# A change to a kernel

A Trainium2 kernel in raw Bass. Each change is traced through the code before it is run; then its result is given, and at the end why.

## The inputs

From the reference program:

~~~python
D_MODEL = 2048
BATCH = 1
SEQ = 512
DEPTH = 1
DEC_BATCH = 1
DEC_SEQ = 64
PAST_LEN = 512
CHUNK = 64
HEAD_DIM = 64
N_HEADS_A = D_MODEL // (2 * HEAD_DIM)
N_KV_A = max(1, N_HEADS_A // 8)
Q_PER_KV = N_HEADS_A // N_KV_A
N_HEADS_B = D_MODEL // (2 * HEAD_DIM)
WINDOW = 128
WIN_CHUNKS = WINDOW // CHUNK
ROPE_THETA = 10000.0
D_FF = 4 * D_MODEL
D_PLE = 256
Q_BLOCK = 128
LN_EPS = 1e-5
ATTN_SCALE = HEAD_DIM ** -0.5
D_A = N_HEADS_A * HEAD_DIM
D_KV_A = N_KV_A * HEAD_DIM
D_B = N_HEADS_B * HEAD_DIM
D_MIX = D_A + D_B
D_IN = D_A + 2 * D_KV_A + 3 * D_B + N_HEADS_B
SPLITS = (D_A, D_A + D_KV_A, D_A + 2 * D_KV_A, D_A + 2 * D_KV_A + D_B,
          D_A + 2 * D_KV_A + 2 * D_B, D_A + 2 * D_KV_A + 3 * D_B)
DEEPNORM_ALPHA = (2.0 * DEPTH) ** 0.25
DEEPNORM_BETA = (8.0 * DEPTH) ** -0.25
kernel_name = "hybrid_swa_sink_fox_stream_step"
_drawn_inputs = setup_inputs
def setup_inputs(seed: int = 0) -> dict:
    key = jax.random.key(seed)
    ks = jax.random.split(key, 24)
    n = jax.random.normal
    f32 = jnp.float32
    swa_len = min(WINDOW, PAST_LEN)
    return {
        "x_prompt": n(ks[0], (BATCH, SEQ, D_MODEL), f32),
        "x_sample": n(ks[1], (DEC_BATCH, DEC_SEQ, D_MODEL), f32),
        "p_prompt": n(ks[2], (DEPTH, BATCH, SEQ, D_PLE), f32),
        "p_sample": n(ks[3], (DEPTH, DEC_BATCH, DEC_SEQ, D_PLE), f32),
        "cache_swa_k": n(ks[4], (DEPTH, DEC_BATCH, swa_len, N_KV_A, HEAD_DIM), f32),
        "cache_swa_v": n(ks[5], (DEPTH, DEC_BATCH, swa_len, N_KV_A, HEAD_DIM), f32),
        "cache_fox_k": n(ks[6], (DEPTH, DEC_BATCH, PAST_LEN, N_HEADS_B, HEAD_DIM), f32),
        "cache_fox_v": n(ks[7], (DEPTH, DEC_BATCH, PAST_LEN, N_HEADS_B, HEAD_DIM), f32),
        "cache_fox_logf": jax.nn.log_sigmoid(3.0 + n(ks[8], (DEPTH, DEC_BATCH, PAST_LEN, N_HEADS_B), f32)),
        "ln0_g": 1.0 + 0.02 * n(ks[9], (D_MODEL,), f32),
        "ln0_b": 0.02 * n(ks[10], (D_MODEL,), f32),
        "w_in": n(ks[11], (DEPTH, D_MODEL, D_IN), f32) * D_MODEL ** -0.5,
        "b_f": 3.0 + 0.5 * n(ks[12], (DEPTH, N_HEADS_B), f32),
        "sinks": n(ks[13], (DEPTH, N_HEADS_A), f32),
        "w_o": n(ks[14], (DEPTH, D_MIX, D_MODEL), f32) * (D_MIX ** -0.5 * DEEPNORM_BETA),
        "ln1_g": 1.0 + 0.02 * n(ks[15], (DEPTH, D_MODEL), f32),
        "ln1_b": 0.02 * n(ks[16], (DEPTH, D_MODEL), f32),
        "w_up": n(ks[17], (DEPTH, D_MODEL, D_FF), f32) * D_MODEL ** -0.5,
        "w_down": n(ks[18], (DEPTH, D_FF, D_MODEL), f32) * (D_FF ** -0.5 * DEEPNORM_BETA),
        "ln2_g": 1.0 + 0.02 * n(ks[19], (DEPTH, D_MODEL), f32),
        "ln2_b": 0.02 * n(ks[20], (DEPTH, D_MODEL), f32),
        "w_pg": n(ks[21], (DEPTH, D_MODEL, D_MODEL), f32) * D_MODEL ** -0.5,
        "b_pg": 0.02 * n(ks[22], (DEPTH, D_MODEL), f32),
        "w_pe": n(ks[23], (DEPTH, D_PLE, D_MODEL), f32) * D_PLE ** -0.5,
    }
def setup_inputs(seed=0):
    import zlib
    import numpy as np
    out = dict(_drawn_inputs(seed))
    spreads = {}
    factors = {'cache_fox_logf': 64.0,
     'ln0_g': 2.766,
     'sinks': 44.536,
     'ln1_g': 2.931,
     'ln1_b': 3.098,
     'ln2_g': 9.548,
     'ln2_b': 9.408,
     'b_pg': 64.0,
     'cache_fox_k': 3.13,
     'cache_fox_v': 4.035,
     'ln0_b': 4.527}
    for name, (base, spread) in spreads.items():
        noise = np.random.default_rng([zlib.crc32(name.encode()), seed]).standard_normal(out[name].shape)
        drawn = base * np.exp(spread * noise) if base else spread * noise
        out[name] = __import__('jax').numpy.asarray(drawn.astype(out[name].dtype))
    for name, factor in factors.items():
        out[name] = (out[name] * factor).astype(out[name].dtype)
    return out
~~~

## The kernel

This version passes the check below. Parts that the changes do not touch are left out, as marked.

~~~python
import concourse.bass as bass
from concourse import mybir
from contextlib import ExitStack
D = 2048
PROMPT, SAMPLE = 512, 64
TOK = PROMPT + SAMPLE
HALF = TOK // 2
KT = D // 128
PAST = 512
WIN = 128
PAD = 16
PAIRS = 8
# ... lines 13 to 17 left out
RING = 4
U_KV = 0
U_QA = U_KV + 6
U_FOX = U_QA + 2 * PAIRS
U_O = U_FOX + 6 * PAIRS
U_MLP = U_O + 2 * KT
U_PE = U_MLP + 12
U_PG = U_PE + 4
# ... lines 26 to 31 left out
T_MLP = T_O + KT
T_PE = T_MLP + 6
# ... lines 34 to 52 left out
def ring_slot(u):
    return u % RING if u < U_PE else (u + 3) % RING
# ... lines 55 to 64 left out
def sums_needed(n, s):
    if edge(n) or n == UPS:
        return {P5: 1, P6: 2, P3: 3, P7: 4}.get(s, 0)
    return {P5: 1, P6: 2, P7: 3, P3: 4}.get(s, 0)
STEPS = 9
SLOTS = STEPS + 5
SWA_FIRST = 15
SWA_SLOTS = {c: c - SWA_FIRST for c in range(SWA_FIRST, SWA_FIRST + SLOTS + 1)}
SPLIT_AT = (11, 13)
# ... lines 74 to 79 stand in the diff
F_SUM = F_G + TOK
F_ALL = TOK + PAST
F_HI = F_X
F_LO = F_HI + F_ALL
F_NHI = F_LO + F_ALL
# ... lines 85 to 95 left out
def lin(const, i, step):
    return const if i is None else i * step + const
# ... lines 98 to 104 left out
    def wait(self, back=0):
# ... lines 106 to 111 left out
class Ahead:
    def __init__(self, split):
        self.split, self.next, self.limit = split, 0, U_PE
    def upto(self, u, i=None, du=0):
        while self.next <= min(u, self.limit - 1):
            self.split(self.next, i, du)
            self.next += 1
# ... lines 119 to 121 left out
    if isinstance(kt, int):
        return tensor[:, kt, :]
    return tensor[:, bass.ds(kt, 1), :].rearrange("p o t -> p (o t)")
def halves(ap):
    return ap.rearrange("p (a b) -> p a b", a=2)
def freed(n):
    return n % 2, n // 2 + 2
LEAD = 8
ROWS_0 = ((0, 128), (128, 128), (256, 128), (384, 128), (512, 64))
ROWS_1 = ((0, 128), (128, 128), (256, 32), (288, 128), (416, 128), (544, 32))
LN_PARTS = ((0, ROWS_0, 0, 3), (0, ROWS_0, 3, 5), (1, ROWS_1, 0, 3), (1, ROWS_1, 3, 6), (2, ROWS_0, 0, 5))
def ln_tokens(p):
    L, rows, a, b = LN_PARTS[p]
    return rows[a][0], rows[b - 1][0] + rows[b - 1][1]
def half_order():
    return [(c, 0) for c in range(LEAD)] + [(c, 1) for c in range(LEAD)] + [(c, None) for c in range(LEAD, KT)]
def half_unit(u, c, h):
    if h == 0:
        return u + min(1 + c // 2, 3)
    return u + 1 + c // 2 if h is None else u + 4 if c == LEAD - 2 else u
def tokens_of(h):
    return slice(0, TOK) if h is None else slice(HALF * h, HALF * h + HALF)
def step_of(s):
    return (s % 2, s // 2)
def span(kind, j):
    head, qt = step_of(j)
    if kind == "swa":
        if qt == 4:
            return SINK_S, 1 + SAMPLE + WIN
        keys = 128 if qt == 0 else 256
        return 512 * (j % 2) + (SINK_A if head == 0 else SINK_B - keys), 1 + keys
    return (512 * (j % 2), 128 * (qt + 1)) if qt < 4 else (0, PAST + SAMPLE)
# ... lines 154 to 157 left out
def build(nc, t):
# ... lines 159 to 162 left out
    with outer:
        def sb(name, shape, dt=f32, scope=outer):
            return scope.enter_context(nc.sbuf_tensor(name, shape, dt))
# ... lines 166 to 173 left out
        lnv = sb("lnv", [128, 6, 6])
        sb("pad", [128, PAD])
        ring = ExitStack()
        w_raw = sb("w_raw", [128, RING, 1024], f32, ring)
        w_hi = sb("w_hi", [128, RING, 1024], f32r, ring)
# ... lines 179 to 188 stand in the diff
        stage_r = sb("stage_r", [128, 7, HALF], f32r, spare)
        spare.close()
        ring.close()
        raw = [[sb(f"raw0_{q}", [128, 1024]) for q in range(4)], [None] * 4]
        o_hi, o_lo = [None] * 3, [None] * 3
        for part, o in (("hi", o_hi), ("lo", o_lo)):
            o[2] = sb(f"o_{part}2", [128, 1024], f32r)
            raw[1][0 if part == "hi" else 1] = sb("raw1_0" if part == "hi" else "raw1_1", [128, 1024])
            o[0] = sb(f"o_{part}0", [128, 1024], f32r)
# ... lines 198 to 204 left out
        x_hi = sb("x_hi", [128, KT, TOK], f32r, lower)
        x_lo = sb("x_lo", [128, KT, TOK], f32r, lower)
# ... lines 207 to 210 left out
        tri_f = sb("tri_f", [128, 128], f32, early)
        tri_s = sb("tri_s", [128, SAMPLE], f32r, early)
        swa = ExitStack()
        sums = sb("sums", [128, 2, TOK], f32, swa)
        S1, S2 = sums[:, 0, :], sums[:, 1, :]
        swa.close()
        sq1 = sb("sq1", [128, 2, Q_COLS], f32r, swa)
        sqs = sb("sqs", [128, 2 * SAMPLE], f32r, swa)
        sq2 = sb("sq2", [128, 2, TOK], f32r, swa)
        sinks = sb("sinks", [128, 2 * PAIRS], f32, swa)
# ... lines 221 to 226 stand in the diff
        bst0 = sb("bst0", [128, 5, 24], f32, swa)
        bf = sb("bf", [16, 1], f32, swa)
        z_t = sb("z_t", [128, TOK], f32, swa)
        rot = sb("rot", [128, TOK], f32, swa)
        rot2 = sb("rot2", [128, TOK], f32, swa)
        k_rot = sb("k_rot", [128, TOK], f32, swa)
# ... lines 233 to 235 left out
        swa.close()
        fox = ExitStack()
        fq1 = sb("fq1", [128, 2, Q_COLS], f32r, fox)
        fq2 = sb("fq2", [128, 2, Q_COLS], f32r, fox)
        fqs1 = sb("fqs1", [128, 2 * SAMPLE], f32r, fox)
# ... lines 241 to 246 stand in the diff
        k_t = sb("k_t", [128, TOK], f32, fox)
        c_t = sb("c_t", [128, PAST], f32, fox)
        fk2 = sb("fk2", [128, 2, TOK], f32r, fox)
        fc2 = sb("fc2", [128, 2, PAST], f32r, fox)
        fox.close()
# ... lines 252 to 256 left out
        c_blk = sb("c_blk", [128, 4, HALF], f32, mlp)
# ... lines 258 to 284 left out
        misc = outer.enter_context(nc.psum_tensor("misc", [128, 2048], f32))
        scores_ps, turn_ps, out_ps = misc[:, 0:1024], misc[:, 1024:1536], misc[:, 1536:2048]
# ... lines 287 to 301 left out
        def tile_ps(n):
            return misc_halves(IN_MISC[n]) if n in IN_MISC else tiles_ps[n % 2][:, :, 0:HALF]
# ... lines 304 to 306 left out
        w_landed = [sem(f"w_landed{k}") for k in range(RING)]
        w_hi_done = sem("w_hi_done")
        w_split = sem("w_split")
        units_begun = sem("units_begun")
        tile_done = sem("tile_done")
# ... lines 312 to 320 left out
        x_hi_done, x_ready = sem("x_hi_done"), sem("x_ready")
# ... lines 322 to 339 left out
        turn_out = sem("turn_out")
        weighed = sem("weighed")
# ... lines 342 to 367 left out
        def wait_freed(eng, n, i=None, dn=0):
            k, count = freed(n)
            eng.wait_ge(tile_free[k], lin(count, i, dn // 2))
# ... lines 371 to 411 left out
        def _(sp):
# ... lines 413 to 417 left out
            def fetch(u, s):
                sp.wait_ge(w_split, u + 1)
# ... lines 420 to 442 left out
            sp.wait_ge(w_split, RING + U_PE)
            for q in range(4):
                quadrant(0, q)
            sp.wait_ge(tile_done, T_MLP + 6)
# ... lines 447 to 457 left out
            for u in range(U_PE, UNITS):
                if u < U_PE + 4:
                    sp.wait_ge(op_ready, place(BATCHES - 1, {0: P3, 1: P3, 2: P7, 3: P4}[ring_slot(u)]) + 1)
# ... lines 461 to 463 left out
                sp.wait_ge(w_split, u + 1)
                sp.dma_start(w_raw[:, ring_slot(u), :], t["w"][u + STREAMED:u + STREAMED + 1].rearrange("o p c -> p (o c)"))\
                    .then_inc(w_landed[ring_slot(u)], 16)
        @block.tensor
        def _(pe):
            def products(dst, hi, lo, xh, xl, first, last, begin=False, parts=(0, 1)):
                ins = None
                for a, (w, x) in enumerate(((hi, xh), (hi, xl), (lo, xh))):
                    for h in parts:
                        ins = nc.tensor.matmul(dst[:, h, :], w, x[:, h * HALF:(h + 1) * HALF],
                                               start=first and a == 0, stop=last and a == 2)
                        if begin and a == 0 and h == parts[0]:
                            ins.then_inc(units_begun, 1)
                return ins
            def tile(n, u, i=None, dn=0, du=0, x_gen=None, between=None, c0=0, free=None):
                wait_freed(pe, n - 2 if free is None else free, i, dn)
                for c in range(KT):
                    if between:
                        between(c0 + c)
                    if c % 8 == 0:
                        pe.wait_ge(w_split, lin(RING + u + c // 8 + 1, i, du))
                    if x_gen is not None:
                        pe.wait_ge(x_ready, 2 + KT * x_gen + c + 1)
                    slot = ring_slot(u + c // 8)
# ... lines 488 to 490 left out
                ins.then_inc(tile_done, 1)
            def half_tile(n, u):
                wait_freed(pe, n - 2)
                for h in range(2):
                    for c in range(KT):
                        if c % 8 == 0 and h == 0:
                            pe.wait_ge(w_split, RING + u + c // 8 + 1)
                        slot = ring_slot(u + c // 8)
                        cut = slice(128 * (c % 8), 128 * (c % 8) + 128)
                        ins = products(tile_ps(n), w_hi[:, slot, cut], w_lo[:, slot, cut], x_hi[:, c, :], x_lo[:, c, :],
                                       c == 0, c == KT - 1, begin=(h, c) in ((0, 0), (1, 8)), parts=(h,))
                    ins.then_inc((half_done, tile_done)[h], 1)
            def half_quad(n, u, L, x_gen, widths=(128,) * 4, between=None):
                if n:
                    wait_freed(pe, n - 2)
                    wait_freed(pe, n - 1)
                for c, h in half_order():
                    if between:
                        between(c, h)
                    if c % 2 == 0 and h != 1:
                        pe.wait_ge(w_split, RING + u + c // 2 + 1)
                    if h == 0:
                        pe.wait_ge(half_ready, LEAD * L + c + 1)
                    else:
                        pe.wait_ge(x_ready, 2 + KT * x_gen + c + 1)
                    slot = ring_slot(u + c // 2)
                    begin = c == 0 if h == 0 else c % 2 == 0 and c > 0
                    for j, width in enumerate(widths):
                        at = 512 * (c % 2) + 128 * j
                        ins = products(tile_ps(n + j)[0:width], w_hi[:, slot, at:at + width], w_lo[:, slot, at:at + width],
                                       x_hi[:, c, :], x_lo[:, c, :], c == 0, c == KT - 1, begin=begin and j == 0,
                                       parts=(0, 1) if h is None else (h,))
                        if c == KT - 1:
                            ins.then_inc(tile_done, 1)
            def quad(n, u, x_gen, widths=(128,) * 4):
                if n:
                    wait_freed(pe, n - 2)
                    wait_freed(pe, n - 1)
                for c in range(KT):
                    if c % 2 == 0:
                        pe.wait_ge(w_split, RING + u + c // 2 + 1)
                    pe.wait_ge(x_ready, 2 + KT * x_gen + c + 1)
                    slot = ring_slot(u + c // 2)
                    for j, width in enumerate(widths):
                        at = 512 * (c % 2) + 128 * j
                        ins = products(tile_ps(n + j)[0:width], w_hi[:, slot, at:at + width], w_lo[:, slot, at:at + width],
                                       x_hi[:, c, :], x_lo[:, c, :], c == 0, c == KT - 1, begin=c % 2 == 0 and j == 0)
                        if c == KT - 1:
                            ins.then_inc(tile_done, 1)
            def block_product(dst, hi, lo, bh, bl, first, last):
                for a, (w, b) in enumerate(((hi, bh), (hi, bl), (lo, bh))):
                    ins = nc.tensor.matmul(dst, w, b, start=first and a == 0, stop=last and a == 2, skip_group_check=True)
                return ins
            def up_operand(s, k):
                if s in TEMP:
                    return t_r[:, k, TEMP[s], 0, :], t_r[:, k, TEMP[s], 1, :]
                kt, cut = {P1: (k, slice(0, HALF)), P2: (8 + k, slice(0, HALF)), P3: (8 + k, slice(HALF, TOK))}[s]
                return x_hi[:, kt, cut], x_lo[:, kt, cut]
# ... lines 549 to 591 left out
            def product(g):
                n, s = batch_of(g)
                dst, slot = bank_of(n, s), g % 3
# ... lines 595 to 662 left out
            def attend(kind, j, pair, i=None, dp=0):
                g0, dg = STEPS * pair, STEPS * dp
                q1, k1, k2 = (sq1, sk1, sk2) if kind == "swa" else (fq1, fk1, fk2)
                p, pt = (s_p, s_pt) if kind == "swa" else (f_p, f_pt)
                if j < STEPS:
                    head, qt = step_of(j)
# ... lines 669 to 674 left out
                    pe.wait_ge(exp_done, lin(g0 + j + (2 if both or j == 0 else 1), i, dg))
# ... lines 676 to 717 left out
                if 3 <= j <= STEPS + 2:
                    s = j - 3
                    head, qt = step_of(s)
                    pe.wait_ge(normed, lin(g0 + s + 1, i, dg))
                    pe.wait_ge(turn_out, lin(g0 + s + 1, i, dg))
                    if qt == 4 and i is not None:
                        settle(pe)
                    cols_ = key_cols(kind, qt, head)
                    if qt == 4 and kind == "fox":
                        pe.wait_ge(exp_done, lin(g0 + STEPS + 2, i, dg))
                    for k, col in enumerate(cols_):
                        if qt < 4:
                            ins = nc.tensor.transpose(turn_ps[:, 128 * k:128 * k + 128], p[:, s % 4, col:col + 128], ident[:, :])
                        else:
                            keys = sample_keys(kind, k)
# ... lines 733 to 741 stand in the diff
                    if qt == 4 and kind == "fox":
                        pe.wait_ge(cv_landed, lin(16 * (pair - PAIRS) + 16, i, 16 * dp))
                    dst = out_ps[:, 128 * qt:128 * qt + 128] if qt < 4 else scores_ps[:, OUT_S:1024]
                    vals = value_tiles(kind, qt)
                    for k, (vt, at) in enumerate(vals):
# ... lines 747 to 754 stand in the diff
                                ins.then_inc(weighed, 1)
            def key_cols(kind, qt, head):
                if kind == "swa":
                    first = 1 - head
                    return [first] if qt == 0 else [first, first + 128] if qt < 4 else [1, 1 + SAMPLE]
                return [128 * k for k in range(qt + 1)]
            def sample_keys(kind, k):
                return SAMPLE if k == (0 if kind == "swa" else 4) else 128
            def value_tiles(kind, qt):
# ... lines 764 to 807 left out
            def fox_between(c, q, i=None, dp=0, slots=FOX_SLOTS):
                pair = PAIRS + q
                if c == 2:
                    wait_freed(pe, T_FOX + 3 * q, i, 3 * dp)
                    pe.wait_ge(exp_done, lin(STEPS * pair + 2, i, STEPS * dp))
# ... lines 813 to 832 left out
            def duo(c, j):
                if c % 4 == 0 and j == 0:
                    pe.wait_ge(w_split, RING + U_O + c // 4 + 1)
                pe.wait_ge(x_ready, 2 + KT + c + 1)
                slot = ring_slot(U_O + c // 4)
# ... lines 838 to 840 left out
                if c == KT - 1:
                    ins.then_inc(tile_done, 1)
# ... lines 843 to 874 left out
            for u in range(4):
                slot = ring_slot(U_PE + u)
                pe.wait_ge(w_split, RING + U_PE + u + 1)
                for j in range(4):
# ... lines 879 to 885 left out
                    ins.then_inc(tile_done, 1)
# ... lines 887 to 898 left out
        def _(act):
            def copy(out, in_, scale=1.0, func=ACT.Copy):
                return nc.scalar.activation(out, in_, func, scale=scale)
            def split(u, i, du):
                act.wait_ge(w_landed[ring_slot(u)], lin(16 * ring_turn(u), i, 4 * du))
# ... lines 904 to 906 left out
                copy(w_hi[:, ring_slot(u), :], w_raw[:, ring_slot(u), :]).then_inc(w_hi_done, 1)
# ... lines 908 to 922 left out
            def ln_apply_halves(L, u, between):
                for c, h in half_order():
# ... lines 925 to 927 left out
                    half, at = h == 0, tokens_of(h)
                    act.wait_ge(half_mul if half else ln_mul, (LEAD if half else KT) * L + c + 1)
                    g, b = 2 * L * KT + c, (2 * L + 1) * KT + c
                    nc.scalar.activation(acc[:, c, at], acc[:, c, at], ACT.Identity, bias=cols[:, b:b + 1],
                                         scale=cols[:, g:g + 1]).then_inc(half_h if half else ln_h, 1)
                    act.wait_ge(half_h if half else ln_h, (LEAD if half else KT) * L + c + 1)
                    copy(x_hi[:, c, at], acc[:, c, at]).then_inc(half_hi if half else x_hi_done, 1)
                    if L == 0 and half:
                        ahead.upto(u + min(1 + c // 2, 3))
            def ln_apply(L, gen, u, first=0, last=KT):
                for c in range(first, last):
                    if c % 2 == 0:
                        ahead.upto(u + 1 + c // 2)
                    act.wait_ge(ln_mul, KT * L + c + 1)
                    g, b = 2 * L * KT + c, (2 * L + 1) * KT + c
                    nc.scalar.activation(acc[:, c, :], acc[:, c, :], ACT.Identity, bias=cols[:, b:b + 1],
                                         scale=cols[:, g:g + 1]).then_inc(ln_h, 1)
                    act.wait_ge(ln_h, KT * L + c + 1)
                    copy(x_hi[:, c, :], acc[:, c, :]).then_inc(x_hi_done, 1)
            def attend(kind, j, pair, i=None, dp=0):
                g0, dg = STEPS * pair, STEPS * dp
                p, pt = (s_p, s_pt) if kind == "swa" else (f_p, f_pt)
                if 3 <= j <= STEPS + 2:
# ... lines 951 to 961 stand in the diff
                    act.wait_ge(negmax, lin(g0 + j + 1, i, dg))
                    act.wait_ge(turned, lin(g0 + 2 + max(0, j - 3), i, dg))
                    at, width = span(kind, j)
                    s = j % 3
                    nc.scalar.activation(p[:, j % 4, 0:width], scores_ps[:, at:at + width], ACT.Exp,
                                         bias=stat[:, s, 0:1], scale=1.0, accum_out=stat[:, s, 1:2]).then_inc(exp_done, 1)
                if j in (12, 14):
                    act.wait_ge(weighed, lin(g0 + 2 + (8 if j == 12 else STEPS), i, dg))
# ... lines 970 to 973 left out
                    else:
                        copy(dst[:, PROMPT:TOK], scores_ps[:, OUT_S:1024]).then_inc(out_free, 1)
                        if kind == "swa" and (i is not None or pair < PAIRS - 1):
                            sinks_in(pair + 1, i, dp)
            def sinks_in(pair, i=None, dp=0):
# ... lines 979 to 981 left out
                copy(scores_ps[64:128, SINK_S:SINK_S + 1], sink_col(pair, 1, i, dp)[64:128]).then_inc(sinks_set, 1)
# ... lines 983 to 1005 left out
            copy(tri_r[:, :], tri_f[:, :]).then_inc(masks, 1)
            copy(tri_s[0:64, :], tri_f[0:64, 0:64]).then_inc(masks, 1)
            copy(tri_s[64:128, :], tri_f[64:128, 64:128]).then_inc(masks, 1)
# ... lines 1009 to 1011 left out
            window(sk1, ck_t, (CACHE_COL, CACHE_COL + WIN))
            act.wait_ge(tile_done, 1)
            copy(halves(z_t[:, :]), tile_ps(T_KV)).then_inc(z_ready, 1)
            act.wait_ge(tile_done, 2)
            copy(halves(va_t[:, :]), tile_ps(T_KV + 1)).then_inc(va_out, 1)
            ahead.upto(U_KV + 9)
            def query_tile(att, i=None, dp=0):
                act.wait_ge(tile_done, lin(T_QA + att + 1, i, dp))
                act.wait_ge(turned_z, lin(5 * att + 5, i, 5 * dp))
                copy(halves(z_t[:, :]), tile_ps(T_QA + att)).then_inc(z_ready, 1)
            query_tile(0)
            act.wait_ge(rot_ready, 1)
            window(sk1, k_rot, (0, TOK))
            act.wait_ge(f_arg, 1)
            nc.scalar.activation(f_tmp[:, F_E:F_E + TOK], f_tmp[:, F_X:F_X + TOK], ACT.Exp, scale=-1.0).then_inc(f_exp, 1)
            act.wait_ge(va_turned, 1)
            copy(sv[:, 0:4, :], scores_ps[:, 0:512].rearrange("p (a b) -> p a b", a=4)).then_inc(sv_ready, 1)
            copy(sv[0:64, 4, :], scores_ps[0:64, 512:640]).then_inc(sv_ready, 1)
            act.wait_ge(sv_ready, 2)
            sinks_in(0)
            ahead.upto(U_QA + 5)
# ... lines 1033 to 1040 left out
            def swa_part(c, att, i=None, dp=0):
# ... lines 1042 to 1045 left out
                if c == QUERY_HI_AT and att:
                    act.wait_ge(rot_ready, lin(att + 2, i, dp))
                    act.wait_ge(scored, lin(STEPS * att, i, STEPS * dp))
                    window(sq1, rot, (0, TOK))
                if c == SAMPLE_SPLIT_AT:
                    act.wait_ge(zeroed_p, ZERO_SWA)
                    act.wait_ge(op_dve, lin(OP_KV + 2 * att + 2, i, 2 * dp))
                    copy(sqs[:, SAMPLE:2 * SAMPLE], sq1[:, 1, PROMPT:TOK]).then_inc(q_sample, 1)
# ... lines 1054 to 1073 left out
            def fox_queries(att, i=None, dp=0):
                act.wait_ge(tile_done, lin(T_FOX + 3 * att + 3, i, 3 * dp))
# ... lines 1076 to 1078 left out
            def fox_values(att, i=None, dp=0):
                act.wait_ge(v_turned, lin(att + 1, i, dp))
                copy(fv[:, 0:4, :], scores_ps[:, 0:512].rearrange("p (a b) -> p a b", a=4)).then_inc(fv_ready, 1)
                copy(fv[0:64, 4, :], scores_ps[0:64, 512:640]).then_inc(fv_ready, 1)
            def fox_sample(att, i=None, dp=0):
# ... lines 1084 to 1088 left out
                copy(fqs2[:, SAMPLE:2 * SAMPLE], fq2[:, 1, PROMPT:TOK]).then_inc(q_sample, 1)
            def operand_high(c):
                if c < 8:
                    act.wait_ge(units_begun, 3 + U_O)
                else:
                    act.wait_ge(tile_done, T_O)
                act.wait_ge(out_free, 1 + 2 * (c + 1))
                copy(x_hi[:, c, :], acc[:, c, :]).then_inc(x_hi_done, 1)
            def fox_pair(q, att, i=None, dp=0):
                for c in range(3 * KT):
# ... lines 1099 to 1114 left out
                    if q is not None:
                        if c == 17:
                            act.wait_ge(tile_done, lin(T_FOX + 3 * q + 1, i, 3 * dp))
                            if q:
                                act.wait_ge(v_out, lin(16 * q, i, 16 * dp))
                            copy(halves(v_t[:, :]), tile_ps(T_FOX + 3 * q)).then_inc(tile_free[(T_FOX + 3 * q) % 2], 1)
                        if c == 33:
                            act.wait_ge(tile_done, lin(T_FOX + 3 * q + 2, i, 3 * dp))
# ... lines 1123 to 1203 left out
            def hidden_tile(v, j, blk):
                if j == 0 and v < 2:
                    act.wait_ge(temp_made, 32 if v else 8)
                    act.wait_ge(h_saved[2 + v], 16)
                if j == 0 and v == 2:
                    act.wait_ge(square_done, 1)
                n = T_MLP + 2 * v + j
                act.wait_ge(tile_done, n + 1)
                for h in range(2):
                    k = (1, 0)[h] if j == 0 else 2 + h
                    ins = nc.scalar.activation(blk[:, k, :], tile_ps(n)[:, h, :], ACT.Relu)
                ins.then_inc(tile_free[n % 2], 1)
                if j == 1:
                    wait_freed(act, n)
                    wait_freed(act, n - 1)
                    act.sem_inc(relu_done, 1)
# ... lines 1220 to 1224 left out
            def operands_hi(v):
# ... lines 1226 to 1241 left out
                if v == 1:
                    act.wait_ge(tile_done, T_MLP + 6)
                else:
                    act.wait_ge(hid_saved, 32 * v)
                copy(staging(x_hi), f_blk[:, 1:8, :]).then_inc(f_hi_done, 1)
# ... lines 1247 to 1281 left out
                    hidden(n - 1)
                if n == UPS and k == 1:
                    squares(FF_PAIRS - 1, hidden_blk(n - 1))
                if n == UPS and k == 6:
                    operands_hi(FF_PAIRS - 1)
            temps_hi(0)
            temps_hi(1)
            ahead.upto(U_MLP + 9)
            temps_hi(2)
            temps_hi(3)
            ahead.upto(U_MLP + 10)
            hidden_tile(0, 0, c_blk)
            hidden_tile(0, 1, c_blk)
            temps_hi(4)
            ahead.upto(U_MLP + 11)
            temps_hi(5)
            squares(0, c_blk)
            temps_hi(6)
            temps_hi(7)
            operands_hi(0)
            hidden_tile(1, 0, c_two)
            hidden_tile(1, 1, c_two)
            hidden_tile(2, 0, c_blk)
# ... lines 1305 to 1319 left out
            ahead.upto(U_PE + 3)
            for n in range(T_PE, T_PE + KT):
                ahead.upto(U_PE + (n - T_PE) // 4 + 2)
                act.wait_ge(tile_done, n + 1)
                copy(halves(pe_out(n - T_PE)), tile_ps(n)).then_inc(tile_free[n % 2], 1)
                if n == T_PE + 10:
                    ln_root(4)
                if n == T_PE + 11:
                    ln_mean(4)
                if n >= T_PE + 12:
                    ln_apply(2, 3, U_PG, n - T_PE - 12, n - T_PE - 11)
            ln_apply(2, 3, U_PG, 4)
            def gate_tile(n, u):
                kt = n - T_PG
                ahead.upto(u + 3)
                act.wait_ge(tile_done, n + 1)
                if kt >= 2:
                    act.wait_ge(gated, kt - 1)
                nc.scalar.activation(halves(ln2_rows[:, n % 2, :]), tile_ps(n), ACT.Sigmoid,
                                     bias=cols[:, 6 * KT + kt:6 * KT + kt + 1]).then_inc(tile_free[n % 2], 1)
            ahead.upto(U_PG + 9)
            for j in range(KT):
                gate_tile(T_PG + j, U_PG + 2 * j)
        @block.vector
        def _(dve):
            chain = Chain(dve, ch_dve)
            V = nc.vector
            def split(u, i, du):
                dve.wait_ge(w_hi_done, lin(u + 1, i, du))
                V.tensor_tensor(w_lo[:, ring_slot(u), :], w_raw[:, ring_slot(u), :], w_hi[:, ring_slot(u), :], ALU.subtract)\
                    .then_inc(w_split, 1)
# ... lines 1351 to 1412 left out
            def ln_apply_halves(L, gen, u, between):
                order = half_order()
                lag = 2 if L else 1
                for m in range(len(order) + lag):
                    if m < len(order):
                        c, h = order[m]
                        half, at = h == 0, tokens_of(h)
                        between(c, h)
                        dve.wait_ge(ln_mu, 2 * L + (1 if half else 2))
                        chain.add(V.tensor_tensor(acc[:, c, at], acc[:, c, at], MEANS[L][:, at], ALU.subtract))
                        chain.wait()
                        V.tensor_tensor(acc[:, c, at], acc[:, c, at], ROOTS[L][:, at], ALU.mult).then_inc(half_mul if half else ln_mul, 1)
                    if m >= lag:
                        c, h = order[m - lag]
                        half, at = h == 0, tokens_of(h)
# ... lines 1428 to 1431 left out
                        dve.wait_ge(half_hi if half else x_hi_done, (LEAD * L if half else KT * gen) + c + 1)
                        V.tensor_tensor(x_lo[:, c, at], acc[:, c, at], x_hi[:, c, at], ALU.subtract).then_inc(half_ready if half else x_ready, 1)
            def ln_apply(L, gen, u):
                dve.wait_ge(ln_mu, 2 * L + 1)
                for c in range(KT + 2):
                    if c < KT:
                        chain.add(V.tensor_tensor(acc[:, c, :], acc[:, c, :], MEANS[L], ALU.subtract))
                        chain.wait()
                        V.tensor_tensor(acc[:, c, :], acc[:, c, :], ROOTS[L], ALU.mult).then_inc(ln_mul, 1)
                    if c >= 2:
                        k = c - 2
                        if k % 2 == 0:
                            ahead.upto(u + 1 + k // 2)
                        dve.wait_ge(x_hi_done, KT * gen + k + 1)
                        V.tensor_tensor(x_lo[:, k, :], acc[:, k, :], x_hi[:, k, :], ALU.subtract).then_inc(x_ready, 1)
            def attend(kind, j, pair, i=None, dp=0):
                g0, dg = STEPS * pair, STEPS * dp
                p = s_p if kind == "swa" else f_p
                if j < STEPS:
                    dve.wait_ge(scored, lin(g0 + j + 1, i, dg))
                    at, width = span(kind, j)
                    V.reduce_max(stat[:, j % 3, 0:1], scores_ps[:, at:at + width], AX, negate=True).then_inc(negmax, 1)
                if 1 <= j <= STEPS:
                    s = (j - 1) % 3
                    dve.wait_ge(exp_done, lin(g0 + j + 2, i, dg))
                    at, width = span(kind, j - 1)
# ... lines 1458 to 1462 left out
            dve.sem_inc(w_split, RING)
            dve.sem_inc(tile_free[0], 2)
            dve.sem_inc(tile_free[1], 2)
            dve.sem_inc(x_ready, 2)
# ... lines 1467 to 1490 left out
            def lows(pairs, count, i=None, dc=0):
                for (dst, src, hi, scale), k in zip(pairs, range(len(pairs))):
                    dve.wait_ge(op_act, lin(count + k + 1, i, dc))
                    ins = V.scalar_tensor_tensor(dst, src, scale, hi, ALU.mult, ALU.subtract).then_inc(op_dve, 1)
                return ins
# ... lines 1496 to 1498 left out
            def turn(r, part, i=None, dr=0):
                out = rot if r else k_rot
                if part == 0:
                    dve.wait_ge(z_ready, lin(r + 1, i, dr))
                    if r:
                        dve.sem_inc(tile_free[(T_QA + r - 1) % 2], 1)
                    if r > 1:
                        dve.wait_ge(op_dve, lin(OP_KV + 2 * r - 2, i, 2 * dr))
                    V.tensor_tensor(out[:, :], z_t[:, :], cos_t[:, :], ALU.mult).then_inc(turned_z, 1)
                    return
                a, b = ((0, 32), (32, 0), (64, 96), (96, 64))[part - 1]
                V.tensor_tensor(rot2[a:a + 32, :], z_t[b:b + 32, :], sin_t[b:b + 32, :], ALU.mult).then_inc(turned_z, 1)
            def rotate(r, i=None, dr=0):
                out = rot if r else k_rot
                dve.wait_ge(turned_z, lin(5 * r + 5, i, 5 * dr))
                V.tensor_tensor(out[:, :], out[:, :], rot2[:, :], ALU.subtract).then_inc(rot_ready, 1)
                dve.wait_ge(rot_ready, lin(r + 1, i, dr))
            def row(col, n=TOK):
                return f_tmp[:, col:col + n]
            def rounded(col):
                return f_tmp.bitcast(f32r)[:, col:col + F_ALL]
            def query_lows(att, i=None, dp=0):
                lows([(sq1[64:128, 0, 0:TOK], rot[0:64, :], sq1[0:64, 0, 0:TOK], SCALE),
                      (sq1[0:64, 1, 0:TOK], rot[64:128, :], sq1[64:128, 1, 0:TOK], SCALE)], OP_KV + 2 * att, i, 2 * dp)
            dve.wait_ge(x_ready, 2 + KT)
            turn(0, 0)
            dve.wait_ge(tile_done, 3)
            dve.wait_ge(h0_saved, 64)
            V.tensor_scalar(halves(row(F_D)), tile_ps(2)[0:16], bf[:, :], None, ALU.add).then_inc(tile_free[0], 1)
            for part in range(1, 5):
                turn(0, part)
            rotate(0)
            wait_freed(dve, 2)
            V.scalar_tensor_tensor(row(F_X), row(F_D), -1.0, row(F_D), ALU.mult, ALU.max).then_inc(f_arg, 1)
            ahead.upto(U_KV + 9)
            for part in range(5):
                turn(1, part)
            dve.wait_ge(f_exp, 1)
            V.tensor_scalar(row(F_W), row(F_E), 1.0, None, ALU.add).then_inc(f_w, 1)
            rotate(1)
            lows([(sk2[0:64, 0, 0:TOK], k_rot[0:64, :], sk1[0:64, 0, 0:TOK], 1.0),
                  (sk2[64:128, 1, 0:TOK], k_rot[64:128, :], sk1[64:128, 1, 0:TOK], 1.0)], 2)
            query_lows(0)
            def gates(k):
                if k == 18:
                    chain.add(V.tensor_scalar(row(F_M), row(F_D), 0.0, None, ALU.min))
                if k == 19:
                    chain.wait()
                    dve.wait_ge(f_w, 1)
                    chain.add(V.tensor_scalar(row(F_D), row(F_W), -1.0, None, ALU.add))
# ... lines 1549 to 1554 left out
                if quarter is not None:
                    part = row(F_R + TOK // 4 * quarter, TOK // 4)
# ... lines 1557 to 1657 left out
            def operand_low(c):
                dve.wait_ge(x_hi_done, KT + c + 1)
                V.tensor_tensor(x_lo[:, c, :], acc[:, c, :], x_hi[:, c, :], ALU.subtract).then_inc(x_ready, 1)
# ... lines 1661 to 1663 left out
            dve.wait_ge(tile_done, T_O)
# ... lines 1665 to 1674 left out
            def residual(dst, n, i=None, dn=0):
                dve.wait_ge(tile_done, lin(n + 1, i, dn))
                d = feature_tile(acc, lin(n - T_O, i, dn)) if dst is None else dst
                if dst is None:
                    V.scalar_tensor_tensor(halves(d), halves(d), ALPHA, tile_ps(n), ALU.mult, ALU.add).then_inc(tile_free[n % 2], 1)
                else:
                    V.tensor_tensor(halves(d), halves(d), tile_ps(n), ALU.add).then_inc(tile_free[n % 2], 1)
# ... lines 1682 to 1711 left out
            def last_half(h):
                tile, ps = acc[:, 15, tokens_of(h)], tile_ps(T_O + 15)[:, h, :]
                s1, s2, wk, sh = (x[:, tokens_of(h)] for x in (S1, S2, WK, SH))
                dve.wait_ge(half_done if h == 0 else tile_done, 1 if h == 0 else T_O + 16)
# ... lines 1716 to 1737 left out
            def temps(k):
# ... lines 1739 to 1742 left out
                if k >= 6:
                    dve.wait_ge(h_saved[k - 6], 16)
                    dve.wait_ge(x_ready, 2 + 3 * KT)
# ... lines 1746 to 1795 left out
            def take_down(n, s):
                m = n - UPS
                c, bb = m // 4, m % 4
                parts = {P1: [(0, 0)], P2: [(0, 0)], P6: [(0, 1)], P5: [(1, 1)], P7: [(1, 1)], P3: [(0, 1)], P4: [(1, 0)]}[s]
                scaled = {P1: [(0, 0)], P6: [(0, 1)], P5: [(1, 1)], P4: [(1, 0)]}.get(s, []) if c == 0 else []
                if m == 0:
                    parts = {P5: [(0, 1), (1, 1)], P7: [(1, 0), (1, 1)]}.get(s, parts)
# ... lines 1803 to 1829 left out
            def operands_lo(v):
# ... lines 1831 to 1839 left out
                V.tensor_tensor(staging(x_lo), f_blk[:, 1:8, :], staging(x_hi), ALU.subtract).then_inc(f_ready, 1)
# ... lines 1841 to 1950 left out
            dve.wait_ge(x_ready, 2 + 4 * KT)
# ... lines 1952 to 1955 left out
        def _(pool):
# ... lines 1957 to 1970 left out
            pool.sem_inc(weighed, 2)
# ... lines 1972 to 1992 left out
            pool.wait_ge(x_ready, 2 + KT)
# ... lines 1994 to 2000 left out
            for new, cached, name in ((k_rot, ck_t, "swa_k"), (va_t, cv_t, "swa_v")):
                pool.dma_start(t[name + "_p"], new[:, PROMPT - WIN:PROMPT]).then_inc(kv_out, 16)
                pool.dma_start(t[name + "_s"][:, 0:WIN - SAMPLE], cached[:, SAMPLE:WIN]).then_inc(kv_out, 16)
                pool.dma_start(t[name + "_s"][:, WIN - SAMPLE:WIN], new[:, PROMPT:TOK]).then_inc(kv_out, 16)
# ... lines 2005 to 2028 left out
            def fox_pair(q, att, i=None, dp=0):
# ... lines 2030 to 2032 left out
                if att is not None:
                    duplicate(fq2, TOK, [(fq2[0:64, 0, 0:TOK], fq1[0:64, 0, 0:TOK]), (fq2[64:128, 1, 0:TOK], fq1[64:128, 1, 0:TOK])],
                              OP_FOX_A + 6 * att + 4, i, df)
                    pool.wait_ge(weighed, lin(2 + STEPS * (PAIRS + att), i, STEPS * dp))
                    if i is not None:
                        settle(pool)
                    pool.dma_start(c_v[:, :, :], dram(t["cv"], att, 1, dp).rearrange("o p k c -> p (o k) c")).then_inc(cv_landed, 16)
# ... lines 2040 to 2050 left out
                pool.wait_ge(scored, lin(STEPS * (PAIRS + q), i, STEPS * dp))
# ... lines 2052 to 2148 left out
def constants():
    import numpy as np
    half = 32
# ... lines 2152 to 2164 left out
def kernel(x_prompt, x_sample, p_prompt, p_sample, cache_swa_k, cache_swa_v, cache_fox_k, cache_fox_v, cache_fox_logf,
# ... lines 2166 to 2181 left out
    fox = np.stack([units(vb).reshape(8, 2, 128, 1024), units(kb).reshape(8, 2, 128, 1024), units(qb).reshape(8, 2, 128, 1024)], 1)
# ... lines 2183 to 2189 left out
    parts = [quads(first), units(qa[:, 128:]), fox.reshape(48, 128, 1024), duo, units(wo[:, 256:]), up[0]]
# ... lines 2191 to 2237 left out
~~~

## The check

Each version is built for the chip and then run in the instruction-level simulator with its race detector on. The run must end, and the outputs must be finite and agree with the reference within bounds. A version can fail by a data race, a semaphore race, a deadlock, NaN or inf, wrong values, a read of memory that it has not written, or a refusal by the build. The simulator fills memory that was never written with NaN and refuses most reads of bytes that still belong to an earlier tile.

## Change 1, to the kernel above

~~~diff
--- before.py
+++ after.py
@@ -74,6 +74,7 @@
 FIRST_SPLIT_AT = (11, 15)
 FOX_SPLIT_AT = (0, 8, 16, 24, 32, 40)
 FIRST_FOX_SPLIT_AT = (11, 13, 27, 29, 35, 43)
+VALUES_AT = {7: (0, 1), 11: (2, 3), 13: (4,)}
 TURN_AT, ROTATE_AT, QUERY_HI_AT, QUERY_LO_AT, SAMPLE_SPLIT_AT, FOX_SAMPLE_AT = 2, 7, 10, 11, 14, 10
 FOX_SLOTS = {5 + 3 * j: [j] for j in range(SLOTS)}
 F_X, F_M, F_E, F_W, F_L, F_D, F_R, F_G = (TOK * k for k in range(2, 10))
@@ -179,10 +180,8 @@
         w_lo = sb("w_lo", [128, RING, 1024], f32r, ring)
         spare = ExitStack()
         s_p = sb("s_p", [128, 4, 2 * 128 + 1], f32, spare)
-        s_pt = sb("s_pt", [128, 2, 256], f32, spare)
         spare.close()
-        f_pt = sb("f_pt", [128, 2, 512 + 2 * SAMPLE], f32, spare)
-        c_v = sb("c_v", [128, 4, 128], f32, spare)
+        f_pt = sb("f_pt", [128, 4, 512], f32, spare)
         spare.close()
         ln1_rows = sb("ln1_rows", [128, 2, TOK], f32, spare)
         spare.close()
@@ -221,6 +220,7 @@
         sk1 = sb("sk1", [128, 2, TOK + WIN], f32r, swa)
         sk2 = sb("sk2", [128, 2, TOK + WIN], f32r, swa)
         sv = sb("sv", [128, 6, 128], f32, swa)
+        s_pt = sb("s_pt", [128, 4, 256], f32, swa)
         cos_t = sb("cos_t", [128, TOK], f32, swa)
         sin_t = sb("sin_t", [128, TOK], f32, swa)
         ident_f = sb("ident_f", [128, 128], f32, swa)
@@ -241,6 +241,8 @@
         fqs2 = sb("fqs2", [128, 2 * SAMPLE], f32r, fox)
         fv = sb("fv", [128, 5, 128], f32, fox)
         f_p = sb("f_p", [128, 4, P_COLS], f32, fox)
+        c_v = sb("c_v", [128, 4, 128], f32, fox)
+        f_pt5 = sb("f_pt5", [128, 2 * SAMPLE], f32, fox)
         fk1 = sb("fk1", [128, 2, TOK], f32r, fox)
         fc1 = sb("fc1", [128, 2, PAST], f32r, fox)
         v_t = sb("v_t", [128, TOK], f32, fox)
@@ -733,9 +735,8 @@
                             dst = scores_ps[0:keys, 512:640] if k == 4 else turn_ps[0:keys, 128 * k:128 * k + 128]
                             ins = nc.tensor.transpose(dst, p[:, s % 4, col:col + keys], ident[:, :])
                     ins.then_inc(turned, 1)
-                if j >= 5 and j % 2 == 1:
-                    s = min(j - 4, STEPS - 1)
-                    qt = step_of(s)[1]
+                for qt in VALUES_AT.get(j, ()):
+                    s = min(2 * qt + 1, STEPS - 1)
                     pe.wait_ge(turn_out, lin(g0 + s + 2, i, dg))
                     if qt == 4:
                         pe.wait_ge(exp_done, lin(g0 + STEPS + 2, i, dg))
@@ -747,8 +748,9 @@
                         keys = sample_keys(kind, k) if qt == 4 else 128
                         for head in range(2):
                             rows = slice(64 * head, 64 * head + 64)
-                            probs = pt[0:keys, head, 128 * k:128 * k + 128] if qt < 4 else \
-                                pt[0:keys, 0, 128 * k + SAMPLE * head:128 * k + SAMPLE * head + SAMPLE]
+                            half = slice(SAMPLE * head, SAMPLE * head + SAMPLE)
+                            probs = pt[0:keys, (2 * qt + head) % 4, 128 * k:128 * k + 128] if qt < 4 else \
+                                f_pt5[0:keys, half] if k == 4 else pt[0:keys, 0, 128 * k:128 * k + 128][:, half]
                             ins = nc.tensor.matmul(dst[rows], vt[0:keys, at, rows], probs,
                                                    start=k == 0, stop=k == len(vals) - 1)
                             if k == len(vals) - 1 and (qt < 4 or head == 1):
@@ -951,11 +953,11 @@
                     s = j - 3
                     head, qt = step_of(s)
                     act.wait_ge(turned, lin(g0 + s + 3, i, dg))
-                    act.wait_ge(weighed, lin(g0 + s + 1, i, dg))
+                    act.wait_ge(weighed, lin(g0 + (2 if s < 4 else 6), i, dg))
                     width = turn_width(kind, qt)
-                    ins = copy(pt[:, s % 2, 0:width], turn_ps[:, 0:width])
+                    ins = copy(pt[:, s % 4, 0:width], turn_ps[:, 0:width])
                     if kind == "fox" and qt == 4:
-                        ins = copy(pt[0:SAMPLE, s % 2, 512:512 + 2 * SAMPLE], scores_ps[0:SAMPLE, 512:512 + 2 * SAMPLE])
+                        ins = copy(f_pt5[0:SAMPLE, :], scores_ps[0:SAMPLE, 512:512 + 2 * SAMPLE])
                     ins.then_inc(turn_out, 1)
                 if j < STEPS:
                     head, qt = step_of(j)
~~~

### Trace

1. The diff, hunk by hunk.
 - `VALUES_AT = {7: (0, 1), 11: (2, 3), 13: (4,)}` is a new table of slots for the value matmuls.
 - `s_pt` [128,2,256] leaves `spare`; `f_pt` becomes [128,4,512]; `c_v` leaves `spare`.
 - `s_pt` [128,4,256] is declared in `swa`.
 - `c_v` and a new `f_pt5` [128,128] are declared in `fox`.
 - PE `attend`: the odd-j rule is replaced by the table loop.
 - PE `attend`: `probs` reads slot `(2 * qt + head) % 4`, with `f_pt5` for k == 4.
 - ACT `attend`: the `weighed` wait becomes `2 if s < 4 else 6`; the copy writes `pt[:, s % 4, ...]`; the fox tail goes to `f_pt5`.

2. The schedule. `STEPS = 9`, and `step_of(s)` is (s % 2, s // 2), so s = 0..8 gives qt 0,0,1,1,2,2,3,3,4. Step s is transposed by PE, and copied by ACT, at j = s + 3. The old values ran at j = 5, 7, 9, 11, 13 for qt 0..4. Now qt 0 and 1 run at j = 7, qt 2 and 3 at j = 11, qt 4 at j = 13. Every qt still occurs once. `weighed` rises twice per qt below 4 and once for qt 4, 9 per pair, so consumers that wait on `2 + STEPS * ...` keep their totals.

3. Does the later issue of the values deadlock? Pool starts `weighed` at 2 (`pool.sem_inc(weighed, 2)`). For s = 0..3 ACT waits `weighed >= g0 + 2`, which means all earlier pairs are finished. For s = 4, at j = 7, ACT waits for g0 + 6, four increments of this pair. PE supplies them at j = 7: qt 0 waits `turn_out` g0 + 3 and qt 1 waits g0 + 5. The transpose wait `turn_out >= g0 + s + 1`, with s = 0 needing no copy of this pair, puts the base at 1, so g0 + 5 means copies 0..3, made by ACT through j = 6. PE's transpose of s = 4 comes before those values and needs g0 + 5 as well. No cycle. At j = 12 ACT waits `g0 + 2 + 8`, and PE has issued eight increments by j = 11. No deadlock here.

4. Shapes of the new reads. Fox qt 3 has four key tiles, 4 x 128 = 512 columns, equal to the new width of `f_pt`. The fifth tile of fox qt 4 goes to `f_pt5[0:SAMPLE, :]`, 128 columns, matching `scores_ps[0:SAMPLE, 512:640]`; the read `f_pt5[0:keys, half]` has keys = 64 and half of 0:64 or 64:128, all written. Swa uses at most two tiles, within 256. For qt 4, `pt[0:keys, 0, ...]` is slot 8 % 4 = 0, the one ACT wrote. These addresses agree.

5. Is each slot free before its reuse? With four slots, step s overwrites what step s - 4 left.
 - s = 0..3: the previous pair's slots were last read by its values; g0 + 2 covers all nine increments of each earlier pair. Ordered.
 - s = 4..7 overwrite steps 0..3, that is qt 0 and 1; g0 + 6 requires four increments, exactly those of qt 0 and 1. Ordered.
 - s = 8 overwrites slot 0, last filled by s = 4 (qt 2, head 0). Its reader is the value matmul of qt 2: `(2 * 2 + 0) % 4` = 0. The wait for s = 8 is still g0 + 6.
 The increment for qt 2 head 0 would be the fifth, value g0 + 7. The wait does not demand it.

6. Does another wait order that read before the s = 8 copy? On ACT at j = 11 the printed path is `act.wait_ge(turned, g0 + 11)`, then `weighed >= g0 + 6`, then `copy(pt[:, 0, 0:width], turn_ps[:, 0:width])`. On PE at j = 11 the transposes come first: s = 8 waits `normed` and `turn_out >= g0 + 9`, its last transpose raises `turned`, and only after that does the loop enter `VALUES_AT[11]` = (2, 3). The base of `turned` is 2, so g0 + 11 is reached by the s = 8 transpose itself, which stands before the qt 2 values in PE order. Nothing ACT waits for lies behind the qt 2 matmuls.

7. Could PE's side hold the two apart instead? The qt 2 values wait `turn_out >= g0 + 5 + 2` = g0 + 7, copies through s = 5; qt 3 waits g0 + 9, copies through s = 7. Neither concerns the s = 8 copy, the tenth value. So after the transpose completes, PE reads slot 0 for qt 2 while ACT, released by the same increment, writes slot 0. The bytes overlap: qt 2 reads columns 0:256 for swa or 0:384 for fox, and the s = 8 copy starts at column 0 and covers the qt 4 keys. The Trainium skill's architecture page says engines run in parallel and synchronize only through semaphores, and calls unsynchronized access to one memory a real hazard.

8. Is it met on pair 0? With g0 = 0: ACT needs `turned` 11 and `weighed` 6; `weighed` is 6 since j = 7. The pair is unordered on the very first swa pair, and again on every later pair, fox included. The old wait, g0 + s + 1 = g0 + 9 for s = 8, required seven increments and so covered the reader.

9. Remaining places. `c_v` is loaded behind `weighed >= 2 + STEPS * (PAIRS + att)`, so the previous reader's values are complete; which swa buffers lie under its new address depends on `Q_COLS` and `P_COLS`, set in lines left out. The space total cannot be formed from the printed lines; `spare` grows from 7168 to 8192 bytes, `s_pt` takes 4096 in `swa`. PSUM destinations of the values are unchanged columns of `out_ps`.

10. Weighing. The space and aliasing questions stay open but show no fault. The slot 0 overwrite is unordered on every pair, from pair 0 on. A late PE read could also give wrong probabilities, but the race detector meets the missing order first. The forecast is a data race between ACT's copy of step 8 into `pt[:, 0]` and PE's qt 2 value matmuls.

Verdict before the run: it fails with a data race (chance of passing: 4 in 100).

### Result

The version failed with a data race.

~~~text
RaceCondition: Single-core race (core 0)
WRITE(s_pt) without proper synchronization with prior op READ(s_pt) which is PE instruction #678, but this WRITE is only synchronized with PE instructions through #677.
Prior Instruction I-1722 :  PE Matmult wait:S[turn_out]>=7 out=[dt.float32@misc_set+1792:[[2048, 64], [1, 128]]] in=[dt.float32@s_pt_set:[[1024, 128], [1, 128]], dt.float32@sv_set+128:[[768, 128], [1, 64]]] start_tensor_calc=True stop_tensor_calc=False tile_size=(128, 64) tile_position=(0, 0) 
Current Instruction I-22055 : ACT Activation wait:S[weighed]>=6 out=[dt.float32@s_pt_set:[[1024, 128], [1, 256]]] in=[dt.float32@misc_set+1024:[[2048, 128], [1, 256]], 0, 1, 0] func=ActivationFunctionType.Copy  update:S[turn_out]++1
~~~

## Trying a fix

Step 5 found it, with steps 6 and 7: I-22055 is ACT's step 8 copy into `s_pt` slot 0 behind `weighed>=6`; I-1722 (`turn_out>=7`, PE #678, one past #677) is the qt 2, head 0 read. The repair must require that head's fifth increment, 7.

~~~diff
--- before.py
+++ after.py
@@ -954,5 +954,5 @@
                     head, qt = step_of(s)
                     act.wait_ge(turned, lin(g0 + s + 3, i, dg))
-                    act.wait_ge(weighed, lin(g0 + (2 if s < 4 else 6), i, dg))
+                    act.wait_ge(weighed, lin(g0 + (2, 6, 7)[s // 4], i, dg))
                     width = turn_width(kind, qt)
                     ins = copy(pt[:, s % 4, 0:width], turn_ps[:, 0:width])
~~~

For s = 8 the wait becomes g0 + 7, the increment on the last qt 2 matmul of head 0, after every read of slot 0. PE needs only copies through step 7 for it, so no cycle arises, and its later increments follow in PE order. Steps 0 to 7 keep their counts. The main risk is a hidden fault where `s_pt`, `c_v` and `f_pt5` now share memory with other buffers; the printed lines leave this open. Chance of passing: 80 in 100.

The patched version failed with a data race.

~~~text
RaceCondition: Single-core race (core 0)
READ(acc) without proper synchronization with prior op WRITE(fc2) that updates forget_rows to 768, but this READ only waited on forget_rows >= 672. The prior op is SDMA packets on SWDGE queue 0 (qPoolDynamic) engines 0,1,2,3 (#101 on engine 0).
Prior Instruction I-31423 :  PL DMACopy out=[dt.float32@fc2_set+512:[[1024, 4], [1, 512]]] in=[dt.float32@rows_c_set+30720:[[512, 4], [1, 512]]] queue=qPoolDynamic mode=Copy oob_is_err=True cce_op=AluOpType.bypass single_packet=False ant_dge_precooked=False  update:S[forget_rows]+=16
Current Instruction I-23079 : ACT Activation wait:S[out_free]>=3 out=[dt.float32r@x_hi_set:[[9216, 128], [1, 576]]] in=[dt.float32@acc_set:[[9216, 128], [1, 576]], 0, 1, 0] func=ActivationFunctionType.Copy  update:S[x_hi_done]++1
Prior Instruction Traceback:
  File
~~~

### A second try, on top of the first

The first fault is gone; another that it hid now shows. I-31423, the prior write on the Pool queue, fills `fc2` from +512. I-23079 is `operand_high(0)`: `out_free>=3` is 1 + 2 * (0 + 1), and it reads `acc`. They share bytes, so its wait for `forget_rows` 672, not 768, matters. The change put `c_v` (2048 bytes) and `f_pt5` (512) before `fc2`, last in `fox`, which moved it up 2560 bytes, likely past the start of `acc`. The traceback is cut. `fox` must shrink back. In `f_pt`, slot 1 serves steps 1 and 5, so columns 384:512 are likely free for `f_pt5`; slot 2 is free after qt 3. There `c_v` fits, if loaded at j = 12 behind ACT's `weighed` g0 + 10.

~~~diff
--- before.py
+++ after.py
@@ -184,4 +184,8 @@
         f_pt = sb("f_pt", [128, 4, 512], f32, spare)
         spare.close()
+        sb("f_pt_low", [128, 896], f32, spare)
+        f_pt5 = sb("f_pt5", [128, 2 * SAMPLE], f32, spare)
+        c_v = sb("c_v", [128, 4, 128], f32, spare)
+        spare.close()
         ln1_rows = sb("ln1_rows", [128, 2, TOK], f32, spare)
         spare.close()
@@ -242,6 +246,4 @@
         fv = sb("fv", [128, 5, 128], f32, fox)
         f_p = sb("f_p", [128, 4, P_COLS], f32, fox)
-        c_v = sb("c_v", [128, 4, 128], f32, fox)
-        f_pt5 = sb("f_pt5", [128, 2 * SAMPLE], f32, fox)
         fk1 = sb("fk1", [128, 2, TOK], f32r, fox)
         fc1 = sb("fc1", [128, 2, PAST], f32r, fox)
@@ -970,4 +972,12 @@
                 if j in (12, 14):
                     act.wait_ge(weighed, lin(g0 + 2 + (8 if j == 12 else STEPS), i, dg))
+                    if kind == "fox" and j == 12:
+                        at = pair - PAIRS
+                        if i is None:
+                            src = t["cv"][at:at + 1]
+                        else:
+                            settle(act)
+                            src = t["cv"][bass.ds(lin(at, i, dp), 1)]
+                        act.dma_start(c_v[:, :, :], src.rearrange("o p k c -> p (o k) c")).then_inc(cv_landed, 16)
                     kt = lin(pair, i, dp)
                     dst = feature_tile(acc, kt)
@@ -2039,5 +2049,4 @@
                     if i is not None:
                         settle(pool)
-                    pool.dma_start(c_v[:, :, :], dram(t["cv"], att, 1, dp).rearrange("o p k c -> p (o k) c")).then_inc(cv_landed, 16)
                 if q is None:
                     return
~~~

`fox` returns to its former size, so `fc2` leaves `acc`, and `spare` stays at 8192 bytes. ACT's `weighed` wait puts the `c_v` load after every qt 3 read, and PE's `cv_landed` wait at j = 13 covers its use, without a cycle. The next pair's copies wait for g0 + 2, after the qt 4 reads. Risks: the looped DRAM index on ACT, `settle(act)`, a left-out use of `c_v`, and the growth of `swa` by `s_pt`. Chance of passing: 57 in 100.

The patched version passed the check.

The patched version passed the check in the simulator and was not run on a chip. Both faults are cured: step 8 waits for slot 0's reader, and `fox` has its former size. The patch gives up the early `c_v` load; ACT now issues it at j = 12, just before its use. "that head's fifth increment" is the pair's fifth. The place of `acc` and the free columns 384:512 were guesses at left-out lines. Pool's `weighed` wait remains and may be unneeded.

## Why change 1 failed

The rule of the first fault: where another engine reads the bytes, what the writer has waited for must order its write after the last read of the bytes written. Here only the `weighed` wait could do that, so it had to count that reader's increment. The Trainium skill's architecture page says that engines meet only through semaphores, so a chip could read overwritten probabilities; not run. Before the change, two slots and a wait that grew with s covered that reader.

The rule of the second: a tensor's address follows from what its stack holds below it. A larger group can therefore lay its last tensor over a neighbour that no wait orders against it. Before the change `c_v` stood in `spare`, and the fifth tile was part of `f_pt`.

The trace in hindsight. The trace's forecast was right. Steps 5 to 8 decided it.

One false number: step 9 says "`spare` grows from 7168 to 8192 bytes". The old fox group is 7168, but `stage_r` in the same stack takes 7 x 288 x 4 = 8064, so the growth is from 8064. Step 9 is also wrong that the values' destinations are all columns of `out_ps`: qt 4 goes to `scores_ps[:, OUT_S:1024]`; the diff changes neither. Neither slip touches the finding.

Step 3's base of 1 for `turn_out` and step 6's base of 2 for `turned` are inferred from waits, as their initial increments are left out. The runs name only the swa pair for the slot 0 overwrite; step 8's fox case was not run.

Step 9 counted `spare` and `s_pt` but not the growth of `fox`, and step 10 left space and aliasing open. That the version was built did not settle the doubt: the second run met an overlap of `fc2` with `acc`. The pass of the patched version, with `fox` at its former size, bears that reading out, though no run tested the move apart from the new place of the load.

To carry over. When a change enlarges a buffer ring and moves its readers later, recount for every reuse, above all the last, unpaired step, whether the writer's wait value includes the last reader's increment, or whether another wait orders the two. When it moves buffers between groups, add up each group that grows and check what lies above it.
